# A change to a kernel

A Trainium2 kernel in Tile. Each change is traced through the code before it is run; then its result is given, and at the end why.

## The inputs

From the reference program:

~~~python
D_MODEL = 1024
BATCH = 1
SEQ = 2048
DEPTH = 2
DEC_BATCH = 1
DEC_SEQ = 64
PAST_LEN = 1024
CHUNK = 64
Q_BLOCK = 128
ROPE_THETA = 500000.0
RMS_EPS = 1e-6
NEG_INF = -1e30
N_AB_LAYERS = (DEPTH + 1) // 2
N_C_LAYERS = DEPTH // 2
A_HEADS = 8
A_NOPE = 64
A_ROPE = 32
A_QK = A_NOPE + A_ROPE
A_V = 64
A_Q_RANK = 384
A_KV_RANK = 256
A_WIDTH = A_HEADS * A_V
A_SCALE = A_QK ** -0.5
B_HEADS = 8
B_HEAD_DIM = 64
B_WIDTH = B_HEADS * B_HEAD_DIM
B_PAST_CHUNKS = 8
B_BAND = B_PAST_CHUNKS * CHUNK
B_MAX_REL = 128
B_SCALE = B_HEAD_DIM ** -0.5
C_HEADS = 16
C_KV_HEADS = 2
C_GROUP = C_HEADS // C_KV_HEADS
C_HEAD_DIM = 64
C_WIDTH = C_HEADS * C_HEAD_DIM
C_WINDOW = 128
C_PAST_CHUNKS = C_WINDOW // CHUNK
C_ROT = C_HEAD_DIM // 4
C_SCALE = C_HEAD_DIM ** -0.5
AB_SIZES = (A_Q_RANK, A_KV_RANK, A_ROPE, A_WIDTH, B_WIDTH, B_WIDTH, B_WIDTH, B_WIDTH)
AB_IN = A_Q_RANK + A_KV_RANK + A_ROPE + A_WIDTH + 4 * B_WIDTH
C_IN = 2 * C_WIDTH + 2 * C_KV_HEADS * C_HEAD_DIM
~~~

The reference program's inputs, by name, type and shape:

~~~text
x_prompt: float32 [1, 2048, 1024]
x_sample: float32 [1, 64, 1024]
cache_a_ckv: float32 [1, 1, 1024, 256]
cache_a_krope: float32 [1, 1, 1024, 32]
cache_b_k: float32 [1, 1, 512, 8, 64]
cache_b_v: float32 [1, 1, 512, 8, 64]
cache_c_k: float32 [1, 1, 128, 2, 64]
cache_c_v: float32 [1, 1, 128, 2, 64]
ab_pre_norm: float32 [1, 1024]
ab_post_norm: float32 [1, 1024]
ab_w_in: float32 [1, 1024, 3232]
ab_q_norm: float32 [1, 384]
ab_kv_norm: float32 [1, 256]
ab_w_uq: float32 [1, 384, 768]
ab_w_ukv: float32 [1, 256, 1024]
ab_rel_bias: float32 [1, 8, 257]
ab_w_out: float32 [1, 1024, 1024]
c_pre_norm: float32 [1, 1024]
c_post_norm: float32 [1, 1024]
c_w_in: float32 [1, 1024, 2304]
c_sinks: float32 [1, 16]
c_w_out: float32 [1, 1024, 1024]
~~~

## The kernel

This version passes the check below. Parts that the changes do not touch are left out, as marked.

~~~python
from contextlib import ExitStack
import concourse.bass as bass
import concourse.tile as tile
from concourse import mybir
from concourse._compat import with_exitstack
F32 = mybir.dt.float32
F32R = mybir.dt.float32r
I32 = mybir.dt.int32
AF = mybir.ActivationFunctionType
ALU = mybir.AluOpType
AX = mybir.AxisListType
PSUM = bass.MemoryType.PSUM
DRAM = bass.MemoryType.DRAM
SEQ, DS, PAST, DM = 2048, 64, 1024, 1024
T = SEQ + DS
TK = T + PAST
EPS = 1e-6
NEG = -1e30
A_SCALE = 96 ** -0.5
KT = DM // 128
CHUNKS = [(0, 384), (384, 384), (768, 256), (1024, 384), (1408, 384), (1792, 320)]
HALVES = [CHUNKS[:3], CHUNKS[3:]]
HBASE = [0, 1024]
HLEN = [1024, 1088]
TLS = True
NPT2 = 7
QUOTA = dict(s=8, g0=12, g4=10, g6=100)
NQ = 2
# ... lines 29 to 35 stand in the diff
LEFT, RATEL = 1, 2
LYLD = 0
PACEW = 2
PACE5 = 0
LAG, LAGE, LAGA = 0, 0, 9
CUT2 = 0
LEAD = 1
PM4 = 4
PT4 = 4
NAUTO5 = 8
NAUTO3 = 4
SP3 = True
NS5, FAST5, SP5 = 0, 2, 1
START3 = 9
PACE3 = 8
LD1, RT1, LD2, RT2 = (2, 2), (3, 5), 3, 2
KEEP, EVEN = 0, 0.4
M2, M3, M5 = 1, 1, 1
TAIL3, NEXT4 = 1, 12
DRDY3 = 2
WLOAD = 1
GROUPS = [(4, 4), (8, 4), (12, 4), (2, 2), (0, 2)]
HALVES4 = [HALVES[1], HALVES[0]]
BLOCKS5 = [*range(8, 16), *range(8)]
SG, SH, SJ, LC = 0, 1, (0,), 3
# ... lines 61 to 67 stand in the diff
    r = []
    o = 0
    while o < n:
        w = min(128, n - o)
        r.append((c0 + o, o, w))
        o += w
    return r
def even_split(w, most=512, unit=32):
    nb = -(-w // most)
    u = w // unit
    out = []
    o = 0
    for j in range(nb):
        n = (u // nb + (1 if j < u % nb else 0)) * unit
        out.append((o, n))
        o += n
    return out
class K:
    pass
class Ring:
    def __init__(self, *pools):
        self.pools, self.n = pools, 0
    def tile(self, *args, **kw):
        self.n += 1
        return self.pools[(self.n - 1) % len(self.pools)].tile(*args, **kw)
@with_exitstack
def kernel_body(ctx, tc, a, o, upto=5):
    nc = tc.nc
    S = K()
    dma = nc.sync.dma_start
    def f(x):
        return x.bitcast(F32)
    dr = ctx.enter_context(tc.tile_pool(name="dr", bufs=1, space=DRAM))
    def scratch(name, shape):
        return dr.tile(shape, F32, name=name)
    sG = scratch("sG", [1024, T])
    sQA = scratch("sQA", [2, 8, 64, T])
    sQR = scratch("sQR", [8, 2, 32, T])
    sKA = scratch("sKA", [2, 8, 64, TK])
    sKR = scratch("sKR", [128, TK])
    sVA = scratch("sVA", [8, SEQ, 128])
    sVS = scratch("sVS", [PAST + DS, 512])
    sQB = scratch("sQB", [2, 8, 64, SEQ])
    sKB = scratch("sKB", [2, 8, 64, SEQ])
    sVB = scratch("sVB", [8, SEQ, 128])
    sE1 = scratch("sE1", [8, 768])
    sE = scratch("sE", [8, 128, 768])
    sM = scratch("sM", [512, T])
    sMB = scratch("sMB", [512, T])
    sH = scratch("sH", [T, 1024])
    sKC = scratch("sKC", [128, 2, 2, T])
    sVC = scratch("sVC", [17 * 128, 256])
    sQC = [scratch(f"sQC{i}", [16, 64, T]) for i in range(2)]
    sGC = scratch("sGC", [1024, T])
    sWO = [scratch(f"sWO{i}", [KT, 128, 2, DM]) for i in range(2)]
    const = ctx.enter_context(tc.tile_pool(name="const", bufs=1))
    ident = const.tile([128, 128], F32, name="ident")
    qbs = const.tile([128, 4, DS], F32, name="qbs")
    kbs = const.tile([128, 4, DS], F32, name="kbs")
    vbs = const.tile([DS, 512], F32, name="vbs")
    small = ctx.enter_context(tc.tile_pool(name="small", bufs=4))
    def pools(st, side):
        def pool(name, bufs, space=None):
            if space is not None:
                return st.enter_context(tc.tile_pool(name=name, bufs=bufs, space=space, side=side, reuse_waits="tile"))
            return st.enter_context(tc.tile_pool(name=name, bufs=bufs, side=side, reuse_waits="tile"))
        return pool
    ORDERED = {mybir.EngineType.PE, mybir.EngineType.DVE, mybir.EngineType.Activation}
    ORDERED2 = ORDERED | ({mybir.EngineType.Pool} if PL2 else set()) | ({mybir.EngineType.SP} if SP2 else set())
    ORDERED3 = ORDERED | {mybir.EngineType.SP} if SP3 else ORDERED
    def manual(on, engines):
        from contextlib import nullcontext
        return tc.manual_schedule(engines=engines) if on else nullcontext()
    def load_row(t, src):
        dma(t, bass.AP(tensor=src.tensor, offset=src.offset, ap=[[0, 128], [1, t.shape[-1]]]))
        return t
    def row_bcast(pool, src, n, name):
        return load_row(pool.tile([128, n], F32, name=name), src)
# ... lines 146 to 169 left out
    def copy(out, in_):
        nc.scalar.activation(out, in_, AF.Copy)
# ... lines 172 to 195 left out
    def norm_chunk(px, raw, xin, pt, src, g_pre, c0, n, start=None):
        X = px.tile([128, 2, KT, 384], F32R, name="X")
        tiles = tok_tiles(c0, n)
# ... lines 199 to 202 left out
        for i, (t0, off, r) in enumerate(tiles):
# ... lines 204 to 207 left out
            xs.append(x)
# ... lines 209 to 211 left out
        for i, (t0, off, r) in enumerate(tiles):
# ... lines 213 to 215 left out
            for k0 in range(0, KT, 4):
# ... lines 217 to 220 left out
                copy(hi, p[:, :, :r])
                lo_of(X[:, 1, k0:k0 + 4, off:off + r], p[:, :, :r], hi)
        return X
    def phase1():
        with ExitStack() as st:
# ... lines 226 to 251 left out
            def v_out(ps, r, t0, vs_row, h0, nh, sV):
                e = ev.tile([128, 4, 2, 64], F32R, name="ev")
                pv = ps[:r].rearrange("p (h d) -> p h d", d=64)
                copy(e[:r, :nh, 0, :], pv)
# ... lines 256 to 258 left out
            def ukv(W, cT, c_off, col0, n, vrow=None):
                for o0, w in even_split(n, 512, 64):
                    for j in range(4):
# ... lines 262 to 266 left out
                        copy(hi[:, :w], p[:, :w])
# ... lines 268 to 271 left out
            def ukv_v(W, cT, c_off, t0, r, vrow):
# ... lines 273 to 277 left out
                else:
                    e = ev.tile([128, 512], F32, name="ev")
                    copy(e[:r], p[:r])
                    dma(sVS[vrow:vrow + r], e[:r])
            def kr_stack(p, r, e, off):
                copy(e[:, off:off + r], p[:, :r])
                lo_of(e[64:128, off:off + r], p[64:128, :r], e[64:128, off:off + r])
            def latent_T(c, r, cT, off, nk):
# ... lines 286 to 289 left out
                copy(hi, p[:, :nk, :r])
# ... lines 291 to 323 left out
            def cached(W):
                for half in range(2):
                    cT = lat.tile([128, 2, 2, 512], F32R, name="lat")
                    krs = ev.tile([128, 512], F32R, name="ev")
                    for i in range(4):
                        t0 = half * 512 + i * 128
# ... lines 330 to 339 left out
                    dma(sKR[:, T + half * 512:T + half * 512 + 512], f(krs))
                    yield from ukv(W, cT, 0, T + half * 512, 512)
                    for i in range(4):
                        ukv_v(W, cT, i * 128, None, 128, DS + half * 512 + i * 128)
# ... lines 344 to 376 left out
            def rot_store(x1, x2, cs, n, c0, dst, d0, hd):
# ... lines 378 to 382 left out
                for i, op in ((0, ALU.subtract), (1, ALU.add)):
# ... lines 384 to 387 left out
                    copy(hi[:, :n], u[:, :n])
# ... lines 389 to 391 left out
            def vb(W, X, c0, n, h0):
                for t0, off, r in tok_tiles(c0, n):
# ... lines 394 to 397 left out
                    else:
                        copy(vbs[:, h0 * 64:h0 * 64 + 256], p[:r, :256])
                    if SEQ - 512 <= t0 < SEQ:
                        e = ev.tile([128, 256], F32, name="ev")
                        copy(e, p[:, :256])
# ... lines 403 to 405 left out
            def fs(W, X, jj, c0, n, kind, j):
# ... lines 407 to 419 left out
                if kind == "k" and c0 + n > SEQ - 512:
                    s0 = max(c0, SEQ - 512)
                    e = ev.tile([128, 512], F32, name="ev")
                    copy(e[:, :n - (s0 - c0)], p[:, s0 - c0:n])
                    for t0, off, r in tok_tiles(s0, c0 + n - s0):
# ... lines 425 to 427 left out
                        copy(e2[:r, :128], p2[:r])
# ... lines 429 to 441 left out
            def weave(main, other, lead, rate):
                acc = 0.0
                for i, _ in enumerate(main):
                    if i >= lead - 1:
                        acc += rate
                    while acc >= 1:
                        next(other, None)
                        acc -= 1
# ... lines 450 to 520 left out
    def phase2():
        with ExitStack() as st:
# ... lines 523 to 525 left out
            ps_s, ps_t, ps_o = (pools(st, "left")("ps_s", PS_S, space=PSUM), pool("ps_t", PS_T, space=PSUM),
# ... lines 527 to 531 left out
            def load_head(h):
                H = K()
                H.h = h
                H.PT = {}
                r0 = h * 64
                H.KA = (hdb if h % 2 else hda).tile([128, TK], F32R, name="KA")
                H.V = hd.tile([128, 16, 128], F32R, name="V")
                H.Q, H.QS = {}, None
                load_q(H, 0)
                for c0, c1 in ((0, 1024), (1024, TK)):
# ... lines 542 to 545 left out
                    if c0 == 0:
                        dma(f(H.V), sVA[h].rearrange("(b p) x -> p b x", p=128))
# ... lines 548 to 558 left out
            def load_q(H, quad):
                H.Q[quad] = load_queries(qp, "Q", H.h, quad * 512, 512)
            class Unit:
# ... lines 562 to 596 left out
                def exp(self, j):
# ... lines 598 to 604 left out
                    acc = self.rsum if self.nb == 1 else self.se[:r, j:j + 1]
                    nc.scalar.activation(self.P[:r, o0:o0 + n], self.s.pop(j)[:r, :n], AF.Exp, bias=self.m[:r, 6:7],
                                         accum_out=acc)
# ... lines 608 to 614 left out
                def turn(self, b0):
                    i, e = self.i, self.i % 2
                    if e == 0:
                        self.H.PT[b0] = ppt.tile([128, 2, 4, 256], F32R, name="PT")
                    elif b0 not in self.H.PT:
                        self.H.PT[b0] = ppt.tile([128, 2, 4, 256], F32R, name="PT")
                        nc.gpsimd.memset(f(self.H.PT[b0][:, :, 0, 0:128]), 0.0)
                    PT = self.H.PT[b0]
                    cnt = min(4, i + 1 - b0)
                    t = ps_t.tile([128, 4, 128], F32, name="t")
# ... lines 625 to 627 left out
                    copy(PT[:, 0, :cnt, es], t[:, :cnt])
                    def low():
                        lo_of(PT[:, 1, :cnt, es], t[:, :cnt], PT[:, 0, :cnt, es])
                        if e == 0 and cnt < 4:
                            nc.gpsimd.memset(f(PT[:, :, cnt, es]), 0.0)
                        if e == 1:
                            avq.append((self.h, i, b0, cnt, PT))
                    if e == 1:
                        self.H.PT.pop(b0)
                    return low
            avq, late, extra, sturn = [], [], [], []
            accs = {}
            def av(task):
                h, i, b0, cnt, PT = task
                if i == "s":
                    return PT[0]()
                H = heads[h]
                if b0 == 0 and i % 4 == 1:
                    accs[h] = ps_o.tile([128, 2, 256], F32, name="acc")
                acc = accs[h]
                for b in range(cnt):
                    for x in range(2):
                        nc.tensor.matmul(acc[:, (i // 2) % 2], H.V[:, b0 + b], PT[:, x, b], start=(b0 + b == 0 and x == 0),
                                         stop=(b0 + b == i and x == 1))
                if b0 + cnt == i + 1 and i % 4 == 3:
                    OT = state[h // 2][0]
                    orow = slice((h % 2) * 64, (h % 2) * 64 + 64)
                    def evac():
                        tbm = sc.tile([64, 512], F32, name="tbm", bufs=2)
                        copy(tbm, acc[64:128].rearrange("p a q -> p (a q)"))
                        nc.vector.tensor_tensor(OT[orow, (i - 3) * 128:(i + 1) * 128],
                                                acc[0:64].rearrange("p a q -> p (a q)"), tbm, op=ALU.add)
                        if h % 2 == 1:
                            extra.append(lambda: finish(h // 2, *state[h // 2], i - 3))
                    late.append(evac)
            def flush():
                while late:
                    late.pop(0)()
            def sample_turn(u):
                PT = ppt.tile([128, 9, DS], F32, name="PT")
                for b0, nb in ((0, 8), (8, 1)):
                    t = ps_t.tile([128, 8, DS], F32, name="t")
# ... lines 670 to 672 left out
                    copy(PT[:kk, b0:b0 + nb], t[:kk, :nb])
                def sample_av():
                    flush()
                    h, H = u.h, u.H
                    acc = ps_t.tile([128, 512], F32, name="t")
                    for b in range(9):
                        kk = 128 if b < 8 else 64
                        nc.tensor.matmul(acc[:64, :DS], H.VS[:kk, b], PT[:kk, b], start=(b == 0), stop=(b == 8))
                    def evac():
                        copy(state[h // 2][0][(h % 2) * 64:(h % 2) * 64 + 64, SEQ:T], acc[:64, :DS])
                        if h % 2 == 1:
                            extra.append(lambda: finish(h // 2, *state[h // 2], 16))
                    late.append(evac)
                u.todo[0] = sample_av
            def finish(hp, OT, rs, b0):
# ... lines 688 to 695 left out
                def rest():
                    p = ps_t.tile([128, 4, 128], F32, name="t")
# ... lines 698 to 700 left out
                    nc.vector.tensor_mul(OT[:, c0:c1], OT[:, c0:c1], pv[:, :c1 - c0])
                    nc.gpsimd.tensor_tensor(OT[:, c0:c1], OT[:, c0:c1], G[:, :c1 - c0], op=ALU.mult)
                    dma(sM[hp * 128:hp * 128 + 128, c0:c1], OT[:, c0:c1])
                extra.append(rest)
# ... lines 705 to 712 left out
            def split_weights():
# ... lines 714 to 716 left out
                for n in range(len(pieces) + 2):
                    if n > 1:
                        dma(pieces[n - 2][0], f(w.pop(n - 2)))
# ... lines 720 to 723 left out
                    if 0 < n <= len(pieces):
# ... lines 725 to 727 left out
                        R.pop(n - 1)
# ... lines 729 to 732 left out
            def open_step(st_):
                h, blocks = st_
                next(splits, None)
                if blocks[0] == 0:
                    if h == 0:
                        heads[0] = load_head(0)
                    if h % 2 == 0:
                        state[h // 2] = (ot.tile([128, T], F32, name="OT"), sc.tile([128, 17, 2], F32, name="rsum", bufs=2))
# ... lines 741 to 748 left out
            cur = open_step(steps[0])
            with manual(M2, ORDERED2):
                for u in cur:
                    for j in range(u.nb):
                        u.score(j)
                for n in range(len(steps)):
                    nxt = open_step(steps[n + 1]) if n + 1 < len(steps) else []
                    S_ = [(u, j) for u in nxt for j in range(u.nb)]
                    T_ = [(u, b0) for u in cur for b0 in u.groups()]
                    E_ = [(u, j) for u in cur for j in range(u.nb)]
# ... lines 759 to 763 left out
                    quota = QUOTA.get("s" if cur[0].sample else f"g{cur[0].i}", max(0, tot - KEEP) if cur[0].i in range(1, 16, 2) else int(tot * EVEN))
                    na = 0
                    while na < len(avq) and sum(t[3] for t in avq[:na]) < quota:
                        na += 1
                    js = jt = ja = je = 0
                    def exps(upto):
                        nonlocal je
                        while je < min(upto, ne):
# ... lines 772 to 777 left out
                    while js < ns or jt < nt or ja < na or je < ne:
                        if js < ns and (jt >= nt or js - LEAD < (jt * ns) / max(nt, 1)):
# ... lines 780 to 782 left out
                            if len(lows) > (LAGE if js >= ns - 1 else LAG):
                                lows.pop(0)()
                            if js == 2:
                                flush()
                        elif jt < nt:
                            u, b0 = T_[jt]
                            exps(at[u] + -(-min((b0 + 4) * 128, u.w) // u.parts[0][1]))
                            if len(lows) >= 3:
                                lows.pop(0)()
                            lows.append(u.turn(b0))
                            exps(je + 1)
                            jt += 1
                        else:
                            exps(ne)
                            while sturn:
                                sturn.pop(0)()
                            while len(lows) > LAGA or lows and ja < na and avq[0][1] == "s":
                                lows.pop(0)()
                            if ja < na:
                                flush()
                                av(avq.pop(0))
# ... lines 804 to 806 left out
                    if extra:
                        extra.pop(0)()
                    while sturn:
                        sturn.pop(0)()
                    if cur[0].sample:
                        cur[0].todo = [None]
                        avq.append((cur[0].h, "s", 0, 4, cur[0].todo))
                        sturn.append(lambda u=cur[0]: sample_turn(u))
                    cur = nxt
            for fn in sturn:
                fn()
            while avq:
                flush()
                av(avq.pop(0))
            flush()
            while extra:
                extra.pop(0)()
    def wout_tile(W, layer, wo):
        w = wo.tile([128, 2, DM], F32R, name=f"Wo{len(W)}")
        dma(f(w), sWO[layer][len(W)])
        W.append(w)
    def load_wout(J, W, layer, wo, pace, first=0):
        while len(W) < KT:
# ... lines 830 to 832 left out
        J.loaded = True
# ... lines 834 to 838 left out
    def out_proj(J, wk, zp, M, W, t0, r, res, g_post, put):
        z0 = J.half.pop(t0, None)
# ... lines 841 to 843 left out
        for c in range(2):
            cs = slice(c * 512, c * 512 + 512)
            p = J.bank()
# ... lines 847 to 849 left out
            else:
                copy(z[:r, cs], p[:r])
            yield 0
            nc.scalar.activation(sq[:r], z[:r, cs], AF.Square, accum_out=ss[:r, c:c + 1])
        def tail():
# ... lines 855 to 861 left out
            for c in range(2):
# ... lines 863 to 867 left out
                elif c == 0:
# ... lines 869 to 876 left out
    def projections(J, wk, zp, W, g_post, src, put):
        while J.n_early:
# ... lines 879 to 881 left out
            MM, t0, r = J.early.pop(0)
            z = zp.tile([128, DM], F32, name="z", bufs=2)
            for c in range(2):
                cs = slice(c * 512, c * 512 + 512)
                p = J.bank()
                yield from products(p[:r], MM, W, r, cs, 0, 4)
                copy(z[:r, cs], p[:r])
                yield 0
            J.half[t0] = z
            J.n_early -= 1
        while True:
# ... lines 893 to 895 left out
            MM, t0, r = J.ready.pop(0)
            while len(J.tails.q) >= 2:
# ... lines 898 to 902 left out
    def jobs(banks):
        J = K()
        J.loaded, J.ready, J.made, J.done, J.banks, J.n, J.credit = False, [], 0, 0, banks, 0, 0.0
        J.last, J.put = False, dma
        J.early, J.half, J.n_early, J.MM = [], {}, 0, {}
        J.side, J.tails, J.load, J.samp = Fill(), Fill(), Fill(), Fill()
        def bank():
# ... lines 910 to 912 left out
        def pump(rate):
            J.credit = min(J.credit + rate, rate + 1)
            while J.credit > 0 and next(J.proj):
# ... lines 916 to 920 left out
        J.bank, J.pump, J.rest = bank, pump, rest
        return J
    class Fill:
        def __init__(self):
            self.q = []
        def add(self, g):
            self.q.append(g)
        def pump(self, n):
            while n > 0 and self.q:
# ... lines 930 to 932 left out
                except StopIteration:
                    self.q.pop(0)
# ... lines 935 to 940 left out
    def phase3():
        with ExitStack() as st, ExitStack() as st_a:
# ... lines 943 to 950 left out
            def load_heads(quad, h0, nh):
                start, cnt = GROUPS[quad]
# ... lines 953 to 959 left out
                for h in range(nh):
                    H = heads[quad, h0 + h] = K()
                    H.Q, H.K, H.b0 = Q[:, :, h], KT_[:, h], b0
            loads = [(quad, h, 4 // cnt) for quad, (_, cnt) in enumerate(GROUPS) for h in range(0, 8, 4 // cnt)]
            own = [[(quad, h + e, j) for e in range(nh) for j in range(GROUPS[quad][1])] for quad, h, nh in loads]
# ... lines 965 to 972 left out
            ps_s, ps_t = pool_a("ps_s3", 2, space=PSUM), pool("ps_t3", 2, space=PSUM)
# ... lines 974 to 978 left out
            for i in range(NPT):
                PT = ppt.tile([128, 2, 6, 256], F32R, name=f"PT{i}")
                nc.gpsimd.memset(f(PT[:, :, 0, 128:256]), 0.0)
                nc.gpsimd.memset(f(PT[:, :, 5, 0:128]), 0.0)
                PTs.append(PT)
            turn = [0]
            def load_values(quad, h0, nh):
                start, cnt = GROUPS[quad]
                b0 = max(0, start - 4)
                nb = start + cnt - b0
                V = hv.tile([128, 8, 128], F32R, name="V")[:, :nh * nb].rearrange("p (h b) x -> p h b x", h=nh)
                for h in range(nh):
                    dma(f(V[:, h]), sVB[h0 + h, b0 * 128:(b0 + nb) * 128].rearrange("(b p) x -> p b x", p=128))
                    heads[quad, h0 + h].V = V[:, h]
            class Unit:
                def __init__(self, quad, h, j):
                    self.quad, self.h, self.j = quad, h, j
                    if j == 0 and h % 2 == 0:
                        OTs[quad, h // 2] = (ot.tile([128, 512], F32, name="OT"),
                                             sc.tile([128, 16, 2], F32, name="rsum", bufs=2))
                    self.H = heads[quad, h]
                    self.i = i = GROUPS[quad][0] + j
                    self.lo = max(0, i - 4)
                    self.w = (i - self.lo + 1) * 128
                    self.rsum = OTs[quad, h // 2][1][:, i, h % 2:h % 2 + 1]
# ... lines 1004 to 1030 left out
                def turn(self, g):
                    b0, nb = g
                    e = self.i % 2
                    if e == 0 and b0 == 0:
                        self.H.PT = PTs[turn[0] % NPT]
                        turn[0] += 1
                    PT = self.PT = self.H.PT
                    s0 = self.lo - self.base + self.off + b0
                    t = ps_t.tile([128, 4, 128], F32, name="t")
                    for b in range(nb):
                        nc.tensor.transpose(t[:, b], self.P[:, (b0 + b) * 128:(b0 + b) * 128 + 128], ident)
                    hi = PT[:, 0, s0:s0 + nb, e * 128:e * 128 + 128]
                    copy(hi, t[:, :nb])
                    return lambda: lo_of(PT[:, 1, s0:s0 + nb, e * 128:e * 128 + 128], t[:, :nb], hi)
                def av(self, half):
                    nblk, off = self.nblk, self.off
                    if half == 0 and self.j == 1:
                        accs[self.quad, self.h] = ps_o.tile([128, 2, 256], F32, name="acc")
                    acc = accs[self.quad, self.h][:, self.j // 2]
                    for b in range(half * (nblk // 2), nblk // 2 if half == 0 else nblk):
                        for x in range(2):
                            nc.tensor.matmul(acc, self.H.V[:, self.base - self.H.b0 + b], self.PT[:, x, off + b],
                                             start=(b == 0 and x == 0), stop=(b == nblk - 1 and x == 1))
                def out(self):
                    OT, rs = OTs[self.quad, self.h // 2]
                    acc = accs.pop((self.quad, self.h))
                    h = self.h
                    tbm = sc.tile([64, 512], F32, name="tbm", bufs=2)
                    n = GROUPS[self.quad][1] * 128
                    copy(tbm[:, :n], acc[64:128].rearrange("p a q -> p (a q)")[:, :n])
                    nc.vector.tensor_tensor(OT[(h % 2) * 64:(h % 2) * 64 + 64, :n],
                                            acc[0:64].rearrange("p a q -> p (a q)")[:, :n], tbm[:, :n], op=ALU.add)
                    if h % 2 == 1:
                        J.side.add(finish(h // 2, OT, rs, *GROUPS[self.quad], h == 7))
            def finish(hp, OT, rs, b0, nb, last=False):
# ... lines 1066 to 1073 left out
                copy(rb[:, :nb], ri[:, :nb, :, None].to_broadcast([128, nb, 2, 64]))
                for _ in range(YR3 if t0 < 512 or t0 == SEQ else 2):
                    yield
                p = ps_t.tile([128, 512], F32, name="t")
                for b in range(nb):
                    nc.tensor.transpose(p[:, b * 128:b * 128 + 128], rb[:, b].rearrange("p a b -> p (a b)"), ident)
                nc.vector.tensor_mul(OT[:, :n], OT[:, :n], p[:, :n])
                nc.gpsimd.tensor_tensor(OT[:, :n], OT[:, :n], G[:, :n], op=ALU.mult)
                yield
                yield
                dma(sMB[hp * 128:hp * 128 + 128, t0:t0 + n], OT[:, :n])
                if last:
                    for d in range(0, n, 128):
                        J.load.add(token_tile(t0 + d, min(128, n - d)))
            def token_tile(t0, r):
                ks = slice(4 if t0 in J.MM else 0, KT)
                M = ld.tile([128, DM], F32, name="M", bufs=1).rearrange("p (k t) -> p k t", k=KT)
                if t0 not in J.MM:
                    dma(M[:, 0:4, :r], sM[:, t0:t0 + r].rearrange("(k p) t -> p k t", p=128))
                dma(M[:, 4:8, :r], sMB[:, t0:t0 + r].rearrange("(k p) t -> p k t", p=128))
                yield
                yield
                while t0 not in J.MM and J.made - J.done >= 2:
                    yield
                J.made += t0 not in J.MM
                MM = J.MM.pop(t0, None) or ld.tile([128, 2, KT, 128], F32R, name="MM", bufs=2)
                copy(MM[:, 0, ks, :r], M[:, ks, :r])
                nc.gpsimd.tensor_tensor(MM[:, 1, ks, :r], M[:, ks, :r], MM[:, 0, ks, :r], op=ALU.subtract)
                for _ in range(DRDY3):
                    yield
                J.ready.append((MM, t0, r))
            def early_tile(t0, r):
                M = ld.tile([128, DM], F32, name="M", bufs=1).rearrange("p (k t) -> p k t", k=KT)
                dma(M[:, 0:4, :r], sM[:, t0:t0 + r].rearrange("(k p) t -> p k t", p=128))
                J.made += 1
                yield
                MM = J.MM[t0] = ld.tile([128, 2, KT, 128], F32R, name="MM", bufs=2)
                copy(MM[:, 0, 0:4, :r], M[:, 0:4, :r])
                nc.gpsimd.tensor_tensor(MM[:, 1, 0:4, :r], M[:, 0:4, :r], MM[:, 0, 0:4, :r], op=ALU.subtract)
                for _ in range(DRDY3):
                    yield
                J.early.append((MM, t0, r))
            def load_cache(hp):
                kc = wk.tile([128, DM], F32, name="x", bufs=2)
                kc = caches[hp] = kc.rearrange("p (x c) -> p x c", x=2)
                for x, src in enumerate((a["cache_b_k"], a["cache_b_v"])):
                    dma(kc[:, x].rearrange("p (b c) -> p b c", b=4),
                        src[:, hp * 128:hp * 128 + 128].rearrange("(b p) c -> p b c", p=128))
            def sample_keys(hp):
                KS = hv.tile([128, 576], F32, name="KS", bufs=1)
                t = ps_t.tile([128, 4, 128], F32, name="t")
                for b in range(4):
                    nc.tensor.transpose(t[:, b], caches[hp][:, 0, b * 128:b * 128 + 128], ident)
                copy(KS[:, 0:512], t.rearrange("p b c -> p (b c)"))
                nc.gpsimd.tensor_copy(KS[:, 512:576], kbs[:, hp])
                OT = ot.tile([128, DS], F32, name="OTs", bufs=4)
                rs = sc.tile([128, 1, 2], F32, name="rss", bufs=4)
                nc.gpsimd.memset(rs, 1.0)
                shared[hp] = KS, OT, rs
            class Sample:
                quad, j = 0, -1
                def __init__(self, h):
                    self.h, self.hp, self.hr = h, h // 2, slice((h % 2) * 64, (h % 2) * 64 + 64)
                    self.KS, self.OT, self.rs = shared[self.hp]
                def score(self):
                    s = self.s = ps_s.tile([128, 2, 512], F32, name="s")
                    for c in range(2):
                        nc.tensor.matmul(s[:64, c, :288], qbs[self.hr, self.hp], self.KS[self.hr, c * 288:c * 288 + 288],
                                         start=True, stop=True)
                    m = self.m = sc.tile([128, 2], F32, name="m", bufs=4)
                    nc.vector.tensor_tensor_reduce(s[:64, :, :288], s[:64, :, :288],
                                                   biases[self.h // 2][:64, self.h % 2, 0:576].rearrange("p (c n) -> p c n", c=2),
                                                   1.0, -3e38, ALU.add, ALU.max, m[:64, 0:1])
                    nc.vector.tensor_scalar(m[:64, 1:2], m[:64, 0:1], -1.0, None, op0=ALU.mult)
                def exp(self):
                    self.P = pp.tile([128, 640], F32, name="P")
                    nc.scalar.activation(self.P[:64, :576].rearrange("p (c n) -> p c n", c=2), self.s[:64, :, :288], AF.Exp,
                                         bias=self.m[:64, 1:2], accum_out=self.rs[:64, 0, self.h % 2:self.h % 2 + 1])
# ... lines 1152 to 1158 stand in the diff
                    PT = self.PT = sc.tile([128, 5, 64], F32, name="PTs", bufs=1)
                    copy(PT[:, 0:4], t[:, 0:4])
# ... lines 1161 to 1173 stand in the diff
            for h in range(8):
                units.insert(units.index((SG, h // SH + 8 - 8 // SH, SJ[h % SH])) + 1, (SG, h, -1))
            def ahead(n):
                if n < len(units) and units[n][2] < 0 and units[n][1] % 2 == 0:
                    load_cache(units[n][1] // 2)
            def keys(n):
                if n < len(units) and units[n][2] < 0 and units[n][1] % 2 == 0:
                    sample_keys(units[n][1] // 2)
            def unit(n):
                quad, h, j = units[n]
                us[n] = Unit(quad, h, j) if j >= 0 else Sample(h)
                us[n].score()
                i = at0.get(units[n], len(loads)) + 1
                if 1 < i < len(loads):
                    load_heads(*loads[i])
                if i < 4:
                    load_bias(i)
                ahead(n + LC)
                keys(n + LK)
            load_values(*loads[0])
            W, us = [], {}
            for n in range(LC):
                ahead(n)
            for n in range(LK):
                keys(n)
            unit(0)
            load_values(*loads[1])
            us[0].exp()
            unit(1)
            g_post = row_bcast(wo, a["ab_post_norm"], DM, "g_post")
            J.proj = projections(J, wk, wk, W, g_post, prompt_or_sample, lambda t0, r: sH[t0:t0 + r])
            J.n_early = NEARLY
# ... lines 1206 to 1214 stand in the diff
                if n + 2 < len(units):
                    unit(n + 2)
                quad, h, j = units[n]
                i = at2.get(units[n], len(loads)) + 1
# ... lines 1219 to 1225 stand in the diff
                    if q < len(gs):
                        lows.append(cur.turn(gs[q]))
# ... lines 1228 to 1244 stand in the diff
                if len(J.side.q) > 1:
                    J.side.pump(1)
                J.rest()
            for n in range(NAUTO3):
                step(n)
            with manual(M3, ORDERED3):
                for n in range(NAUTO3, len(units)):
                    step(n)
                for v, half in avs:
                    v.av(half)
                v.out()
            st_a.close()
            J.banks += [(ps_t, "t"), (ps_o, "acc")]
            if PUTQ:
                J.put = (None, nc.scalar, nc.gpsimd)[PUTQ].dma_start
            with manual(MT3, {mybir.EngineType.SP}):
                while J.done < 17:
                    J.side.pump(TAIL3)
                    J.rest()
                    J.last = J.done == 16
                    J.pump(4)
                    if J.done >= NEXT4 and S.start4 and upto >= 4:
                        S.start4 = S.start4()
                J.side.drain()
                J.tails.drain()
    def phase4():
        with ExitStack() as st, ExitStack() as st_m:
            pool, pool_m = pools(st, "left"), pools(st_m, "left")
            px0, pw0 = pool("px4", 1), pool("pw4", 1)
            raw, rows, xin = pool_m("raw4", 6), pool_m("rows4", 1), pool_m("xin4", 2)
            px, pw = Ring(px0), Ring(pw0)
            g_pre = row_bcast(rows, a["c_pre_norm"], DM, "g_pre")
            pt = pool_m("pt4", PT4, space=PSUM)
            w_in = a["c_w_in"]
            kcs = rows.tile([128, 17, 2, 8], F32, name="ckcs")
            dma(kcs, a["ckrope"])
            SLOT = 2 * KT * 384
            def k_stack(kt, r, dst, off):
                p = pt.tile([128, 2, 128], F32, name="pt")
                for g in range(2):
                    nc.tensor.transpose(p[:, g, :r], kt[:r, g].rearrange("p a d -> p (a d)"), ident[:r, :r])
                hi = dst[:, :, 0, off:off + r]
                copy(hi, p[:, :, :r])
                lo_of(dst[:, :, 1, off:off + r], p[:, :, :r], hi)
            def dup(kt, r):
                nc.gpsimd.tensor_copy(kt[:r, :, 1], kt[:r, :, 0])
            def kv(W, X, c0, n):
                for t0, off, r in tok_tiles(c0, n):
                    p = pm.tile([128, 512], F32, name="pm")
                    mm3(p[:r, :256], lambda x, k: X[:, x, k, off:off + r], lambda y, k: W[:, y, k, :], KT)
                    ti = t0 // 128
                    kt = ev.tile([128, 2, 2, 64], F32, name="kt", bufs=2)
                    tm = ev.tile([128, 4, 2, 8], F32, name="tm", bufs=2)
                    pk = p[:r, :128].rearrange("p (g d) -> p g d", g=2)
                    copy(kt[:r, :, 0], pk)
                    x1, x2 = pk[:, :, 0:8], pk[:, :, 8:16]
                    cs = kcs[:r, ti, 0][:, None].to_broadcast([r, 2, 8])
                    sn = kcs[:r, ti, 1][:, None].to_broadcast([r, 2, 8])
                    nc.vector.tensor_mul(tm[:r, 0], x1, cs)
                    nc.vector.tensor_mul(tm[:r, 1], x2, sn)
                    nc.vector.tensor_mul(tm[:r, 2], x2, cs)
                    nc.vector.tensor_mul(tm[:r, 3], x1, sn)
                    nc.vector.tensor_sub(kt[:r, :, 0, 0:8], tm[:r, 0], tm[:r, 1])
                    nc.vector.tensor_add(kt[:r, :, 0, 8:16], tm[:r, 2], tm[:r, 3])
                    dup(kt, r)
                    pv = p[:r, 128:256].rearrange("p (g d) -> p g d", g=2)
                    v2 = ev.tile([128, 2, 2, 64], F32R, name="v2", bufs=2)
                    copy(v2[:r, :, 0], pv)
                    lo_of(v2[:r, :, 1], pv, v2[:r, :, 0])
                    dma(sVC[t0:t0 + r], f(v2[:r]).rearrange("p g a d -> p (g a d)"))
                    k2 = ev.tile([128, 2, 2, 128], F32R, name="k2", bufs=2)
                    k_stack(kt, r, k2, 0)
                    dma(sKC[:, :, :, t0:t0 + r], f(k2[:, :, :, :r]))
                    if t0 >= SEQ - 128:
                        vo = ev.tile([128, 128], F32, name="vo", bufs=2)
                        copy(vo[:r], p[:r, 128:256])
                        for dk, src in ((0, kt[:r, :, 0]), (1, vo[:r])):
                            dst = o[6 + dk] if t0 < SEQ else o[12 + dk][64:128]
# ... lines 1323 to 1325 left out
            def cached():
# ... lines 1327 to 1333 left out
                copy(S.VCS[:, :, 0], pv)
# ... lines 1335 to 1356 left out
            def left_over(bank, ev):
                put = None
                for c0, n in HALVES4[1][:LEFT]:
                    for jj, j in enumerate((5, 6, 7)):
                        p = bank()
# ... lines 1362 to 1385 left out
            for hf in range(2):
                for col, specs in pieces[hf]:
# ... lines 1388 to 1391 left out
                    for ci, (c0, n) in enumerate(HALVES4[hf]):
# ... lines 1393 to 1403 left out
                        for jj, j in enumerate(specs):
# ... lines 1405 to 1411 left out
                            elif j >= 2:
                                queries(ev, p, j, c0, n)()
                            elif j == 1:
# ... lines 1415 to 1422 left out
                                for i, op in ((0, ALU.subtract), (1, ALU.add)):
# ... lines 1424 to 1426 left out
                                    copy(hi[:, :n], u[:, :n])
# ... lines 1428 to 1436 left out
    def phase5():
        with ExitStack() as st:
# ... lines 1439 to 1441 left out
            ps_s, ps_t = pool("ps_s5", 2, space=PSUM), pool("ps_t5", 2, space=PSUM)
# ... lines 1443 to 1460 left out
            class Soft:
# ... lines 1462 to 1485 left out
                def turn(self, k0, kk):
                    t = ps_t.tile([128, 512], F32, name="t")
                    for c in range(4):
                        nc.tensor.transpose(t[:kk, c * 128:c * 128 + 128], self.P[:, c, k0:k0 + kk], ident)
                    PT = ppt.tile([128, 2, 512], F32R, name="PT")
                    copy(PT[:kk, 0], t[:kk])
                    return PT, lambda: lo_of(PT[:kk, 1], t[:kk], PT[:kk, 0])
            def values(acc, PT, V, kk, first, last):
                for x in range(2):
                    nc.tensor.matmul(acc, V, PT[:kk, x], start=(first and x == 0), stop=(last and x == 1))
            def gate(OT, ri, t0, r):
# ... lines 1497 to 1499 left out
                for g in range(2):
                    rb = sc.tile([128, 4, 2, 64], F32, name="rb", bufs=2)
                    if r == 128:
                        copy(rb, ri[:, g].rearrange("p e c -> p c e")[:, :, :, None].to_broadcast([128, 4, 2, 64]))
# ... lines 1504 to 1506 left out
                    rbs.append(rb)
                for _ in range(YRB if r == 128 else YRS):
                    yield
                for g in range(2):
                    t = ps_t.tile([128, 512], F32, name="t")
# ... lines 1512 to 1515 left out
                    if r == 128:
                        nc.vector.tensor_tensor(OT[:, js], OT[:, js], tv, op=ALU.mult)
                    else:
                        for e in range(2):
                            er = slice(e * 64, e * 64 + 64)
                            nc.vector.tensor_tensor(OT[er, js, :r], OT[er, js, :r], tv[er, :, er], op=ALU.mult)
                    yield
                nc.gpsimd.tensor_tensor(OT[:, :, :r], OT[:, :, :r], G[:, :, :r], op=ALU.mult)
                while J.made - J.done >= 2 or not J.mm:
# ... lines 1525 to 1528 left out
                copy(MM[:, 0, :, :r], OT[:, :, :r])
                nc.gpsimd.tensor_tensor(MM[:, 1, :, :r], OT[:, :, :r], MM[:, 0, :, :r], op=ALU.subtract)
# ... lines 1531 to 1533 left out
                J.ready.append((MM, t0, r))
# ... lines 1535 to 1552 left out
            class Unit(Soft):
# ... lines 1554 to 1561 left out
                def av(self):
                    acc = self.acc = ps_o.tile([128, 512], F32, name="acc")
                    for b, PT in enumerate(self.tasks):
                        values(acc, PT, self.B.VC[:, b, self.g], 128, b == 0, b == self.B.nb - 1)
                def out(self):
                    B, g, e = self.B, self.g, self.e
                    if (g, e) == (0, 0):
                        while J.open >= 2:
# ... lines 1570 to 1572 left out
                        B.OT = ot.tile([128, 8, 128], F32, name="OT", bufs=2)
                    tbm = sc.tile([64, 512], F32, name="tbm", bufs=2)
                    copy(tbm, self.acc[64:128])
                    nc.vector.tensor_tensor(B.OT[e * 64:e * 64 + 64, g * 4:g * 4 + 4].rearrange("p j q -> p (j q)"),
                                            self.acc[0:64], tbm, op=ALU.add)
                    if (g, e) == (1, 1):
                        ri = sc.tile([128, 2, 2, 4], F32, name="ri", bufs=2)
                        nc.vector.reciprocal(ri, B.rs)
                        J.side.add(gate(B.OT, ri, B.i * 128, 128))
            def sample():
# ... lines 1583 to 1589 left out
                OT = ot.tile([128, 8, DS], F32, name="OTs", bufs=1)
                rs = sc.tile([128, 2, 4], F32, name="rss", bufs=1)
                yield
                for g in range(2):
# ... lines 1594 to 1603 left out
                    acc = ps_t.tile([128, 512], F32, name="t")
                    values(acc, PT0, S.VCS[:, g].rearrange("p a d -> p (a d)"), 128, True, False)
                    values(acc, PT1, VC[:64, g], 64, False, True)
                    tbm = sc.tile([64, 512], F32, name="tbm", bufs=2)
                    copy(tbm, acc[64:128])
                    av = acc[0:64].rearrange("p (j e q) -> p j e q", e=2, q=64)
                    tv = tbm.rearrange("p (j e q) -> p j e q", e=2, q=64)
                    for e in range(2):
                        nc.vector.tensor_tensor(OT[e * 64:e * 64 + 64, g * 4:g * 4 + 4], av[:, :, e], tv[:, :, e], op=ALU.add)
# ... lines 1613 to 1615 left out
                J.side.add(gate(OT, ri, SEQ, DS))
# ... lines 1617 to 1620 left out
            cur = Unit(*units[0])
# ... lines 1622 to 1629 left out
            left = S.left_over(J.bank, ev)
            def pump(rate):
                if J.mm:
                    return J.pump(rate)
# ... lines 1634 to 1636 left out
            us = {0: cur, 1: Unit(*units[1])}
# ... lines 1638 to 1643 left out
            def step(n):
                cur, prv, nxt = us.get(n), us.get(n - 1), us.get(n + 1)
# ... lines 1646 to 1652 left out
                for b in range(2):
                    low = None
                    if cur and b < cur.B.nb:
                        PT, low = cur.turn(b * 128, 128)
                        cur.tasks.append(PT)
# ... lines 1658 to 1660 left out
                    if b == 0 and prv:
                        prv.av()
                if prv:
                    prv.out()
                    us.pop(n - 1)
# ... lines 1666 to 1676 left out
            with manual(M5, ORDERED | {mybir.EngineType.SP}):
                for n in range(NAUTO5, len(units) + 1):
                    step(n)
                J.banks += [(ps_t, "t"), (ps_o, "acc")]
                while J.done < 17:
# ... lines 1682 to 1702 left out
    elif upto == 3:
# ... lines 1704 to 1713 left out
def _rope_tables(np):
    pos = np.concatenate([np.arange(SEQ), PAST + np.arange(DS)]).astype(np.float32)
    def cs(rot):
        half = rot // 2
        inv = np.power(np.float32(500000.0), -np.arange(half, dtype=np.float32) * np.float32(2.0) / np.float32(rot))
# ... lines 1719 to 1757 left out
def build(arrays, upto=5):
# ... lines 1759 to 1765 left out
    for i, s in enumerate(_OUT_2D):
        o.append(nc.dram_tensor(f"out_{i}_dram", s, F32, kind="ExternalOutput").ap())
# ... lines 1768 to 1776 left out
~~~

## The check

Each version is built for the chip and then run in the instruction-level simulator with its race detector on. The run must end, and the outputs must be finite and agree with the reference within bounds. A version can fail by a data race, a semaphore race, a deadlock, NaN or inf, wrong values, a read of memory that it has not written, or a refusal by the build. The simulator fills memory that was never written with NaN and refuses most reads of bytes that still belong to an earlier tile. Tile gives a tile its slot at its first write; tiles of one tag take their slots in the order in which the code first writes them, while other ready work may be reordered; a deadlock over slots is found when the kernel is built.

## Change 1, to the kernel above

~~~diff
--- before.py
+++ after.py
@@ -29,7 +29,7 @@
 PS_S, PS_T = 4, 3
 PL2, SP2, WSB = 1, 0, 2
 EX0 = 3
-NEARLY, PACEA, RATEA = 1, 2, 1.0
+NEARLY, PACEA, RATEA = 2, 2, 1.0
 LK, YR3 = 1, 3
 YRB, YRS = 1, 2
 MT3, PUTQ = 0, 0
@@ -61,7 +61,7 @@
 TAIL = 1
 DRDY = 2
 DPUT = 1
-RATE3 = 1.9
+RATE3, RATES = 1.9, 3.3
 RATE5 = 4.0
 TERMS = ((0, 0), (0, 1), (1, 0))
 def tok_tiles(c0, n):
@@ -1152,7 +1152,8 @@
                 def groups(self):
                     return [0]
                 def turn(self, g):
-                    t = ps_t.tile([128, 5, 64], F32, name="t")
+                    bank = ps_t.tile([128, 8, 64], F32, name="t")
+                    t, self.acc = bank[:, 0:5], bank[:64, 7]
                     for b in range(5):
                         kk = 128 if b < 4 else 64
                         nc.tensor.transpose(t[:kk, b], self.P[:64, b * 128:b * 128 + kk], ident[:64, :64])
@@ -1161,13 +1162,12 @@
                     copy(PT[:64, 4], t[:64, 4])
                     return lambda: None
                 def av(self, half):
-                    self.acc = ps_t.tile([128, 512], F32, name="t")
                     VS = caches[self.hp][:, 1].rearrange("p (b c) -> p b c", b=4)
                     for b in range(5):
                         V = VS[:, b, self.hr] if b < 4 else vbs[:, self.h * 64:self.h * 64 + 64]
-                        nc.tensor.matmul(self.acc[:64, :64], V, self.PT[:128 if b < 4 else 64, b], start=(b == 0), stop=(b == 4))
+                        nc.tensor.matmul(self.acc, V, self.PT[:128 if b < 4 else 64, b], start=(b == 0), stop=(b == 4))
                 def out(self):
-                    copy(self.OT[self.hr, :64], self.acc[:64, :64])
+                    copy(self.OT[self.hr, :64], self.acc)
                     if self.h % 2 == 1:
                         J.side.add(finish(self.hp, self.OT, self.rs, 16, 1, self.h == 7))
             units = [(quad, h, j) for quad in range(len(GROUPS)) for h in range(8) for j in range(GROUPS[quad][1])]
@@ -1206,9 +1206,8 @@
             J.load.add(load_wout(J, W, 0, wo, PACE3, PACEA))
             for t0, r in ((SEQ, DS), (512, 128))[:NEARLY]:
                 J.samp.add(early_tile(t0, r))
-            avs, late = [], None
+            avs, late = [], []
             def step(n):
-                nonlocal late
                 cur = us.pop(n)
                 if n + 1 in us:
                     us[n + 1].exp()
@@ -1219,7 +1218,7 @@
                 if 1 < i < len(loads):
                     load_values(*loads[i])
                 lows, gs = [], cur.groups()
-                rate = RATEA if J.n_early else RATE3
+                rate = RATEA if J.n_early else RATE3 if GROUPS[quad][1] == 4 else RATES
                 J.samp.pump(1)
                 for q in range(2):
                     J.pump(rate / 3)
@@ -1228,17 +1227,17 @@
                 if avs:
                     v, half = avs.pop(0)
                     v.av(half)
-                    if half and (v.j == GROUPS[v.quad][1] - 1 or v.j < 0):
-                        late = v.out
+                    if half and v.j == GROUPS[v.quad][1] - 1:
+                        late.append(v.out)
                 J.pump(rate / 3)
                 for fn in lows:
                     fn()
-                if late:
-                    late()
-                    late = None
                 if cur.j < 0:
-                    avs.append((cur, 1))
-                elif cur.j % 2 == 1:
+                    cur.av(1)
+                    late.append(cur.out)
+                while late:
+                    late.pop(0)()
+                if cur.j % 2 == 1:
                     avs.extend([(cur, 0), (cur, 1)])
                 if not J.loaded:
                     J.load.pump(WLOAD)
~~~

### Trace

1. The diff, hunk by hunk.
- `NEARLY` 1 → 2: a second `early_tile`, for tokens 512 to 639. Touches tags `M` (1 slot), `MM` (2), `z` (2), and `J.made`, `J.early`, `J.half`, `J.n_early`.
- `RATES = 3.3`: a new name, read in `step`.
- `Sample.turn`: the tile becomes `[128, 8, 64]`, with `t = bank[:, 0:5]` and `self.acc = bank[:64, 7]`. Tag `t` of `ps_t3`, two banks.
- `Sample.av` and `Sample.out`: the separate accumulator goes; both use `self.acc` directly.
- `late` becomes a list and `nonlocal` goes.
- `rate` depends on `GROUPS[quad][1]`.
- The end of `step`: a sample does `av(1)` and `out` in its own step and no longer goes through `avs`.

2. `early_tile` run twice. `J.samp` is a first-in first-out `Fill`, pumped at least once per step. The SEQ generator loads `M`, sets `made` = 1, yields, writes `MM` k 0 to 3, yields `DRDY3` = 2 times and appends to `J.early`. The second then loads `M` for 512, sets `made` = 2 and takes the second `MM` slot. Does the one `M` slot deadlock? The second load is written after both readers of the first `M`, the ACT copy and the Pool subtract, so its wait is on earlier code. Both generators end within about the first ten steps.

3. Are the two `MM` slots then both held, with a third wanted? Sample 7 follows unit (0,7,0), because `SG, SH, SJ` = 0, 1, (0,) inserts (0,h,-1) after (0,h,0). Its `finish(..., last)` enters `J.side` at that step. The unit finish for head 7 of group (4,4) comes only in step (1,0,1), so `token_tile(SEQ)` is queued first, then 512, 640, 768 and 896.
- SEQ and 512 are in `J.MM`, so both skip the `made - done` loop, pop their tiles and fill k 4 to 7 (`ks = slice(4, KT)`).
- 640 finds `made` = 2 and yields until `done` is 1, that is, until SEQ has been projected. Only then does it ask for an `MM`, and the SEQ readers are already written.

Slots come from the free ones, so nothing waits on later code. At the end `made` has counted 17 once each: the two early ones in `early_tile`, the fifteen others in `token_tile`.

4. `z`, two slots. The `while J.n_early` loop allocates `z` for SEQ, then for 512, into `J.half`. `out_proj` begins with `z0 = J.half.pop(t0, None)`; how `z0` becomes `z` stands in left-out lines 841 to 843, and the guard at 879 to 881 is left out too. The printed `z[:r, cs]` and `else: copy(z[:r, cs], p[:r])` are consistent with reuse. Third use, tile 640: `while len(J.tails.q) >= 2` stands before it, so at most one tail is open, and FIFO order makes the SEQ tail the finished one. Its slot is free. Within printed lines no cycle appears.

5. Who writes k 0 to 3 of tile 512? `sM` comes from phase 2, and the load from `sM` is a tracked DRAM read. `MM[:, :, 0:4]` is written in `early_tile`, k 4 to 7 in `token_tile`. Row count 128 fills the whole tile. No unwritten bytes are read.

6. `turn` and the shared bank. 8 × 64 × 4 = 2048 bytes, exactly one bank. `t` covers columns 0 to 319, and `acc` is partitions 0 to 63, columns 448 to 511: shape [64, 64]. The matmul has V as [128 or 64, 64] and PT as [128 or 64, 64], so M = 64 and N = 64: shapes agree. `copy(self.OT[self.hr, :64], self.acc)` is [64, 64] on both sides, from PSUM to SBUF on ACT. Legal.

7. Does `start=(b == 0)` destroy the transposed scores in the same bank? The Trainium skill's PSUM page says `first_mm` clears written-bits over the bank and the quadrants, not the data, so columns 0 to 319 keep theirs. Those columns are in any case copied first. Conversely, could the transposes clear the accumulator's bits halfway? All five transposes come in `turn`, and the five matmuls stand in one Python loop with none between; `J.pump` writes to other tiles. With b = 0 opening and b = 1 to 4 adding, the sum is whole. Columns 320 to 447 are never written, and never read.

8. ACT against PE in that bank. The same page makes a simultaneous access by two engines to one bank and quadrant an error, disjoint columns included. Matmul b = 0 reads `PT[:, 0]`, made by the first copy; the second, `copy(PT[:64, 4], t[:64, 4])`, might still be reading the bank. Does anything hold b = 0 back? Both accesses are to one tile, and dependencies within a PSUM tile are tracked by bank: any same-bank pair of two engines is serialized. So b = 0 waits for both copies. The same rule orders the `out` copy after b = 4. No conflict.

9. Bank lifetime. `bank` lives from `turn` to `out`, both in one step. Between them come `v.av(half)` (on `ps_o`), `J.pump` and `lows`. `gs` is [0], so the sample writes one `t` tile. The next `t` user, a unit turn, `sample_keys` or `finish`, is written later and finds the other slot or waits on earlier code. Even in the first `NAUTO3` = 4 steps, where (0,0,-1) is step 1, the accumulator needs only PT, `caches` and `vbs`, none of which awaits a later `t`. The old version needed two tiles here; this one needs one.

10. `avs` and `late`. Head 0 of quad 0 runs j = 0, -1, 1, 2, 3. Step 1 appends two; step 2 pops half 0; step 3 pops half 1 and appends two. Next head: j = 0 pops (3, 0). In j = -1, (3, 1) is popped, `late` gets the unit's `out`, then `cur.av(1)` and the sample's `out`; both are drained. The unit's `accs.pop` comes after its `av(1)`. Last group (2,2 and 0,2): j = 0 pops, j = 1 pops and appends two, so after the final step `avs` holds exactly the two halves of the last unit, and the closing `v.out()` is hers. No output is dropped. Could a sample fall through into `cur.j % 2 == 1`? In Python -1 % 2 is 1, so yes: the old `elif` is gone and the new line is a plain `if cur.j % 2 == 1:`.

11. Following that. `cur.j` is `j = -1` in class `Sample`. After `cur.av(1)` and the drained `late`, `avs.extend([(cur, 0), (cur, 1)])` runs for each of the eight samples. So step 10's count is wrong: five steps per head bring six entries. At j = 1, step 2, `v.av(0)` on sample 0 runs again: five matmuls into `self.acc`, a view of `bank`, reading `self.PT` and `caches`. `v.j == 3` is false, so no second `out`.

12. What do the repeats meet? The `t` bank is now used one or two steps or more after its `out`, with unit turns taking `t` tiles between. Each sample adds two entries; the backlog grows by one per head, to about eight. Sample h's `PTs` has `bufs=1`: sample h + 1 writes it five steps later, while repeats of sample h come later still once the backlog passes five. From then a new `PTs` tile (and `t` tiles past the two slots) must wait for readers written after it, on an ordered PE: the release of the old tile depends on all its accessors. Already at sample 0, `bank` is held to entry (0, 1), popped at j = 2.

13. Backlog by hand: after (0,0,-1) 2; j = 1 pops to 1, adds to 3; j = 2 leaves 2; j = 3 leaves 1, adds to 3. Head 1: j = 0 leaves 2, -1 pops to 1, adds to 3; j = 1: 4; j = 2: 3; j = 3: 4. Gain one per head. At head h sample entries wait behind h others: by head 4 or 5 the last repeat of one sample lands after the next sample's `turn` writes `PTs`. Before that, `bank` is in use over several unit turns, which leave one `t` slot. With a backlog at the end, the closing loop also calls `v.out()` once only, for the last, so heads whose half 1 falls there lose their `out`.

14. Quads 1 to 4 bring two entries per two steps, so about eight remain at the end: the last heads' `out` for all but one would never run, and `J.side` would lack finishes. `while J.done < 17` would then never see tile 17: token tiles of the last group hang on h = 7, the one `out` that does run, but earlier `OT` halves are unwritten. Before that, the ordered PE meets a transpose for a new `PTs` or `t` whose slot waits on a later matmul: a slot cycle found at build.

15. Weighing. The early tiles, shared bank and rates hold. The lost `elif` re-enqueues each sample; certain on every schedule. Slot reuse in `PTs` and `t` against later readers is met first, at build, so a deadlock is forecast; stale or missing outputs would come after.

Verdict before the run: it deadlocks (chance of passing: 4 in 100).

### Result

The version deadlocked.

~~~text
DeadlockException: Deadlock detected!
Tile t_16366 (needed by I-16367, InstMatmult from kernel.py::1041) is waiting for a slot of tag 't' (without tag= or offset=, a tile's tag is its name) of pool 'ps_t3' (bufs=2); all of that tag's slots are held by t_16319, t_16361.
Tile V_16409 (needed by I-16410, InstDMACopy from kernel.py::991) is waiting for a slot of tag 'V' (without tag= or offset=, a tile's tag is its name) of pool 'hv3' (bufs=2); all of that tag's slots are held by V_16034, V_16205.
If the tiles on a line above must be live at the same time, raise bufs= for their tag or give some of them another tag.
  line 1773, in kernel: nc, feed = build(arrange(np, inputs))
  line 1767, in build: with tile.TileContext(nc, schedule_with_timeline_sim=TLS) as tc:
~~~

## Trying a fix

Step 11 found it: `-1 % 2` is 1, so samples enter `avs` again. Late halves keep `t_16319` and `t_16361` in `ps_t3`, and `V_16034` and `V_16205` in `hv3`, against the transpose at 1041 and the load at 991. The test must exclude samples.

~~~diff
--- before.py
+++ after.py
@@ -1238,5 +1238,5 @@
                 while late:
                     late.pop(0)()
-                if cur.j % 2 == 1:
+                if cur.j > 0 and cur.j % 2 == 1:
                     avs.extend([(cur, 0), (cur, 1)])
                 if not J.loaded:
~~~

Only odd unit turns now add two entries. Each is popped in the next two steps, samples included, so the queue never passes two and the closing loop holds just the last unit. A sample's bank ends with its own `out`. The risks left are the second early tile, whose `z` and `MM` handling rests partly on left-out lines, and the bank shared by transposes and accumulator; both trace cleanly, so a pass is likely. Chance of passing: 90 in 100.

The patched version passed the check.

The run confirms that excluding samples from `avs` removes the deadlock; the patched version was not run on a chip. The patch cures the fault and gives up nothing of the change, whose hunks passed only together. "Late halves keep `t_16319` and `t_16361`" goes too far: t_16361 is likely the waiting unit's own first tile, kept for its `lows`. The `V` line likely only follows from the stall.

## Why change 1 failed

A unit of five blocks needs two `t` tiles, since one holds four blocks, and their last readers, the `lows`, are written only after both turns and after `v.av(half)`. With `bufs=2`, a sample's `bank` held for a queued repeat, and the first tile kept for its `low`, which in the stopped step must wait for the popped `v.av` on the same `PT`, the second turn finds no slot. In the scheduled order of the engine that transpose stands ahead of the repeat that would free the bank. The slot rule comes from the message, the order from the code of `step`. Before the change, `elif` after `if cur.j < 0:` kept samples from the odd test.

On a chip. The build stops while the instructions are being ordered, so no program exists and nothing reaches a chip.

The trace in hindsight. Steps 10 to 12 decided it: the lost `elif`, the repeats and `bank` held by them. They did not see that the step of a five-block unit needs both `t` slots when its first `low` must wait for the popped `v.av` on the same `PT`, so the wait comes sooner than step 13 puts it.

Step 3: "comes only in step (1,0,1)" is false here; with ten entries queued it would be (1,2,1). Steps 12 and 14: "to about eight" and "about eight remain" should be ten (3 + h after head h). Step 12's "once the backlog passes five" should be once it reaches five. Step 13: "by head 4 or 5" for the `PTs` overlap should be head 3, whose last repeat comes five steps later, in the next sample's step after its `turn`. Step 1's "no longer goes through `avs`" and step 9's bank lifetime, "both in one step", are false for this version, as steps 11 and 12 show. So are step 9's claim that the next `t` user "finds the other slot or waits on earlier code", since the repeats are written later, and step 10's "exactly the two halves of the last unit" and "No output is dropped", which step 11 takes back. Step 14's "would then never see tile 17" is false too: the closing `v.out()` is that of h = 7, whose `finish` queues the last group's token tiles, so all 17 tiles are queued and the fault there would be the missing outputs.

Step 14's later outcomes were not run. The pass of the patched version shows that the early tiles, step 4's `z` slots among them, and the shared bank meet the check together. The dropped outputs of step 14 go with the repair.

To carry over. When an `elif` becomes an `if` in a step loop, evaluate its condition for every unit kind, the negative index included. Then count how many slots one step needs at once before an entry queued for later steps may keep one.
